# A change to a kernel

A Trainium2 kernel in raw Bass. Each change is traced through the code before it is run; then its result is given, and at the end why.

## The inputs

From the reference program:

~~~python
D_MODEL = 1024
BATCH = 1
SEQ = 512
DEPTH = 1
CTX_LEN = 256
GRID_W = 64
ATTN_HEADS = 8
ATTN_KV_HEADS = 2
ATTN_GROUP = ATTN_HEADS // ATTN_KV_HEADS
HEAD_DIM = 128
ROPE_AXIS_DIM = HEAD_DIM // 2
ROPE_THETA = 10000.0
Q_BLOCK = 128
GDN_HEADS = 8
GDN_DK = 128
GDN_DV = 128
GDN_CHUNK = 64
SHORT_CONV = 3
D_FF = 2816
FFN_CONV = 3
NORM_EPS = 1e-6
ATTN_Q_W = ATTN_HEADS * HEAD_DIM
ATTN_KV_W = ATTN_KV_HEADS * HEAD_DIM
GDN_QK_W = GDN_HEADS * GDN_DK
GDN_V_W = GDN_HEADS * GDN_DV
GDN_CONV_W = 2 * GDN_QK_W + GDN_V_W
IN_SPLITS = (ATTN_KV_W, ATTN_KV_W, GDN_CONV_W, 2 * GDN_HEADS, 2 * GDN_HEADS, ATTN_Q_W, GDN_V_W, 2 * D_MODEL)
CTX_COLS = 2 * ATTN_KV_W + GDN_CONV_W + 4 * GDN_HEADS
IN_COLS = CTX_COLS + ATTN_Q_W + GDN_V_W + 2 * D_MODEL
DEPTH_2 = 2
CHUNK = 64
D_MIX = D_MODEL
POOL_WIDTH = D_MIX // 4
DIFF_WIDTH = D_MIX // 2
GLA_WIDTH = D_MIX // 4
POOL_WINDOWS = (2, 4, 8, 16)
POOL_GROUPS = len(POOL_WINDOWS)
POOL_GDIM = POOL_WIDTH // POOL_GROUPS
EPS = 1e-6
def setup_inputs(seed=0):
    out = dict(first_inputs(seed))
    for name, value in second_inputs(seed + 1).items():
        if name != "x":
            out[name + "_2"] = value
    return out
def setup_inputs(seed=0):
    import zlib
    import numpy as np
    out = dict(_drawn_inputs(seed))
    spreads = {}
    factors = {'q_norm_w': 8.0,
     'k_norm_w': 8.0,
     'gdn_norm_w': 5.855,
     'ffn_conv_b': 4.752,
     'diff_lq2_2': 5.708,
     'gla_b_gate_2': 3.51,
     'gla_norm_g_2': 3.23}
    for name, (base, spread) in spreads.items():
        noise = np.random.default_rng([zlib.crc32(name.encode()), seed]).standard_normal(out[name].shape)
        drawn = base * np.exp(spread * noise) if base else spread * noise
        out[name] = jnp.asarray(drawn.astype(out[name].dtype))
    for name, factor in factors.items():
        out[name] = (out[name] * factor).astype(out[name].dtype)
    return out
~~~

## The kernel

This version passes the check below. Parts that the changes do not touch are left out, as marked.

~~~python
from contextlib import ExitStack, nullcontext
import concourse.bass as bass
import numpy as np
from concourse import mybir
F32 = mybir.dt.float32
F32R = mybir.dt.float32r
ALU = mybir.AluOpType
ACT = mybir.ActivationFunctionType
AX_X = mybir.AxisListType.X
P = 128
D = 1024
KD = D // P
LAT, CTX = 512, 256
TOK = LAT + CTX
TT, TL = TOK // P, LAT // P
EPS = 1e-6
HD = 128
# ... lines 18 to 28 left out
KF2 = FF2 // P
DH2 = 4
GLA_C = 64
NCH = LAT // GLA_C
RING = 4
# ... lines 34 to 39 stand in the diff
def _vec_columns():
    at = 0
    for name, n in (("c", 16), ("b_mod", 48), ("q_norm", 1), ("k_norm", 1), ("conv_qkv", 72),
                    ("gdn_norm", 1), ("ffn_w", 132), ("ffn_b", 44), ("final", 8), ("a_log", 16),
                    ("dt_bias", 16), ("norm1", 16), ("norm2", 16), ("final2", 8), ("diff_norm", 8),
# ... lines 45 to 50 left out
def _table_columns():
    at = 0
    for name, n in (("ones", P), ("ident", P), ("eps", 1), ("sel", 15), ("le", P), ("ge", P), ("lt", P), ("gt", P),
# ... lines 54 to 62 left out
def shape_tables():
    r, c = np.arange(P)[:, None], np.arange(P)[None, :]
    t = np.zeros((P, NTAB), np.float32)
    def put(name, a):
        t[:, TAB[name]:TAB[name] + a.shape[1]] = a
# ... lines 68 to 73 left out
    r32, c32 = r % 32, np.arange(32)[None, :]
    up = [((r32 // b) % 2 == 0) & (c32 // b == r32 // b + 1) for b in (1, 2, 4, 8, 16)]
    lo = [((c32 // b) % 2 == 0) & (r32 // b == c32 // b + 1) for b in (1, 2, 4, 8, 16)]
    put("ident32", (r32 == c32) * 1.0)
    odd = [np.arange(32) // b % 2 == 1 for b in (1, 2, 4, 8, 16)]
    put("one_up", up[0][:, odd[0]] * -1.0)
    put("one_lo", lo[0][:, ~odd[0]] * -1.0)
    put("join_up", np.concatenate([u[:, o] for u, o in zip(up[1:], odd[1:])], 1) * -1.0)
    put("join_lo", np.concatenate([u[:, ~o] for u, o in zip(lo[1:], odd[1:])], 1) * -1.0)
# ... lines 83 to 90 left out
    put("keep", np.broadcast_to((np.arange(LAT) % GLA_C != 0)[None, :] * 1.0, (P, LAT)))
    win = np.array([[POOL_WINDOWS[2 * tile + (p // 64)] for p in range(P)] for tile in range(2)])
    cnt = np.minimum(np.arange(LAT)[None, None, :] + 1, win[:, :, None])
    put("inv_count", (1.0 / cnt).transpose(1, 0, 2).reshape(P, 2 * LAT))
# ... lines 95 to 101 stand in the diff
    ang = np.stack([(row[None, :] * inv[:, None]), (col[None, :] * inv[:, None])]).astype(np.float32)
    ang = np.repeat(ang[:, None], 2, 1).reshape(P, LAT)
    rope = np.concatenate([np.cos(ang), np.sin(ang)], 1).astype(np.float32)
    return t, rope
class Signal:
    def __init__(self, sem):
        self.sem, self.base, self.total = sem, 0, 0
    def one(self):
        self.total += 1
        return self.sem, 1
    def dma(self):
        self.total += 16
        return self.sem, 16
    def at(self, n):
        return self.sem, self.base + n
def build(nc, t_vecs, t_mats, t_tabs, t_rope, t_x, t_w, out):
    with ExitStack() as top:
        signals = {}
        def sig(name):
            if name not in signals:
                signals[name] = Signal(top.enter_context(nc.semaphore(name)))
            return signals[name]
        joint = []
        def stage_block():
            return nullcontext(joint[-1]) if joint else nc.Block()
        def stage_end():
            for s in signals.values():
                s.base = s.total
        taken = {}
        def start_of(shape):
            return ROW if int(np.prod(shape)) >= ROW else 32
        def sb(ctx, name, *shape):
            taken[name] = taken.get(name, 0) + 1
            name = name if taken[name] == 1 else f"{name}_{taken[name]}"
            return ctx.enter_context(nc.sbuf_tensor(name, [P, *shape], F32, align_bytes=start_of(shape)))
        def sbr(ctx, name, *shape):
            taken[name] = taken.get(name, 0) + 1
            name = name if taken[name] == 1 else f"{name}_{taken[name]}"
            return ctx.enter_context(nc.sbuf_tensor(name, [P, *shape], F32R, align_bytes=start_of(shape)))
        def far_pair(ctx, name, *shape):
            taken[name] = taken.get(name, 0) + 1
            return tuple(ctx.enter_context(nc.sbuf_tensor(f"{name}_{part}{taken[name]}", [P, *shape], F32R, side="right",
                                                          align_bytes=ROW))
                         for part in ("hi", "lo"))
        def as_f32(a):
            return a.bitcast(F32)
        mod = sb(top, "mod", 48, 2)
        ring = sb(top, "ring", RING, UNIT)
        w_hi, w_lo = sbr(top, "w_hi", 2, UNIT), sbr(top, "w_lo", 2, UNIT)
        tabs = sb(top, "tabs", NTAB)
        vecs = sb(top, "vecs", NVEC)
        ps = top.enter_context(nc.psum_tensor("ps", [P, 8, 512], F32))
        def vec(name, i=0, n=1):
            return vecs[:, VEC[name] + i:VEC[name] + i + n]
# ... lines 156 to 175 stand in the diff
            for kind, n in (("pin", 2), ("gq", 1), ("gk", 1), ("gr", 2), ("gg", 1), ("dq", DH2), ("dk", DH2),
                            ("gv", 2), ("dv", 4)):
                part[kind] = t_w[f"in2_{layer}"][at_unit:at_unit + n]
                at_unit += n
            by_head = [part[kind][h:h + 1] for h in range(DH2) for kind in ("dk", "dq")]
            t_w = {**t_w, f"in2_{layer}": sum([part["gg"], part["gk"], part["gq"], part["gv"], part["dv"], part["pin"]] +
# ... lines 182 to 188 stand in the diff
        def stream_weights(sp, n_stage, ahead=RING, beyond=0):
            at["stage_end"] = unit_used.base + max(n_stage, 1) - (0 if ahead else 1) + beyond
# ... lines 191 to 218 stand in the diff
                                        as_f32(w_hi[:, slot, 0:width]), ALU.subtract).then_inc(*lo_ok.one())
# ... lines 220 to 230 stand in the diff
            for k in range(nk):
                for wi, xi in ((0, 0), (0, 1), (1, 0)):
                    for a, b in ((0, min(n_tok, LAT)), (LAT, n_tok)):
                        if a < b:
                            mm = nc.tensor.matmul(dst[:, a:b], w[wi][:, k * P:(k + 1) * P],
                                                  src[xi][:, k0 + k, a:b], start=start and k == wi == xi == 0,
                                                  stop=stop and k == nk - 1 and wi == 1)
            return mm
        def product_tok(pe, w, src, dst_of, n_tiles, cols, k0=0, nk=KD, start=True, stop=True):
            for t in range(n_tiles):
                for k in range(nk):
                    for xi, wi in ((0, 0), (0, 1), (1, 0)):
                        mm = nc.tensor.matmul(dst_of(t), src[xi][:, k0 + k, t * P:(t + 1) * P],
                                              w[wi][:, k * cols:(k + 1) * cols],
# ... lines 245 to 417 stand in the diff
            for k in range(KD):
                pe.wait_ge(*low.at(k + first))
                mm = product(pe, tuple(p[:, k * P:(k + 1) * P] for p in w), src, dst, LAT, k0=k, nk=1,
                             start=k == 0, stop=k == KD - 1)
# ... lines 422 to 424 left out
        def stage_attn_inputs(h, q, kk, vtok, spare, t1, rope, q_ss):
            evac = sig("gemm_evac")
            rope_in, sq_ok, ss_ok, root_ok = sig("rope_in"), sig("qk_sq"), sig("qk_ss"), sig("qk_root")
            rs_ok, n_ok, rot_ok = sig("qk_rstd"), sig("qk_normed"), sig("qk_rot")
            cos_ok, sin_ok, done = sig("qk_cos"), sig("qk_sin"), sig("qk_done")
            items = [(kk[:, i, :], TOK, "k_norm") for i in range(KV_HEADS)] + \
                    [(q[:, i, :], LAT, "q_norm") for i in range(HEADS)]
            n_items = len(items)
            with ExitStack() as s:
                sq, root = (spare[:].rearrange("p t n -> p (t n)")[:, a * 2 * TOK:(a + 1) * 2 * TOK]
                            .rearrange("p (b n) -> p b n", b=2) for a in range(2))
                with stage_block() as block:
                    @block.sync
                    def _(sp):
                        sp.dma_start(rope[:], t_rope).then_inc(*rope_in.dma())
                        stream_weights(sp, 1 + n_items)
                    @block.tensor
                    def _(pe):
                        pe.wait_ge(*sig("tabs_rest").at(0))
                        for a in range(2):
                            w = unit(pe)
                            product_tok(pe, w, h, lambda t: ps[:, 2 + t, 0:KV_HEADS * P], TT, KV_HEADS * P, k0=4 * a,
                                        nk=4, start=a == 0, stop=a == 1).then_inc(*unit_used.one())
                        for n in range(n_items + 2):
                            if 0 < n < n_items:
                                w = unit(pe)
                                pe.wait_ge(*evac.at(max(n, 2)))
                                product(pe, w, h, pair(n % 2), items[n][1]).then_inc(*unit_used.one())
                            if 1 <= n <= n_items:
                                i = n - 1
                                pe.wait_ge(*sq_ok.at(i + 1))
# ... lines 456 to 480 left out
                    def _(act):
                        split_hi(act, 0)
                        for n in range(n_items + 1):
                            if n == 1:
# ... lines 485 to 488 left out
                                nc.scalar.copy(vtok, ps[:, 2:2 + TT, 0:KV_HEADS * P]).then_inc(*evac.one())
                            if n < n_items:
# ... lines 491 to 495 left out
                                nc.scalar.activation(sq[:, n % 2, 0:m], pair(n % 2)[:, 0:m],
                                                     ACT.Square).then_inc(*sq_ok.one())
# ... lines 498 to 502 left out
                            if 0 < n <= KV_HEADS:
# ... lines 504 to 506 left out
                                nc.scalar.activation(root[:, i % 2, 0:m], pair(2)[:, 0:m], ACT.Sqrt,
                                                     scale=1.0 / HD, bias=tab("eps", 0, 1)).then_inc(*root_ok.one())
                        act.wait_ge(*ss_ok.at(n_items))
                        nc.scalar.activation(q_ss, ps[:, 4, 0:HEADS * TL], ACT.Sqrt, scale=1.0 / HD,
                                             bias=tab("eps", 0, 1)).then_inc(*root_ok.one())
                    @block.vector
                    def _(dve):
                        for j in range(3):
                            split_lo(dve, j)
                        for n in range(n_items + 2):
# ... lines 517 to 527 left out
                            for i in ((n - 2, n - 1) if n - 1 == KV_HEADS else (n - 1,) if n - 1 > KV_HEADS else
# ... lines 529 to 534 left out
                                dve.wait_ge(*rope_in.at(16))
# ... lines 536 to 542 left out
                    def _(pool):
                        pool.wait_ge(*rope_in.at(16))
                        for i in range(n_items):
# ... lines 546 to 550 left out
                            nc.gpsimd.tensor_tensor(x, x, t1[:, i % 2, :], ALU.add).then_inc(*done.one())
            stage_end()
        def stage_attention(q, kk, vtok, pt, spill, q_scale):
# ... lines 554 to 560 left out
            with ExitStack() as s:
# ... lines 562 to 568 left out
                with stage_block() as block:
                    @block.sync
                    def _(sp):
                        stream_weights(sp, 0)
                        for h in range(HEADS):
                            sp.wait_ge(*o_ok.at(h + 1))
                            sp.dma_start(spill[h], o[:, h % 2, :]).then_inc(*spilled[h % 2].dma())
# ... lines 576 to 634 left out
                    def _(act):
                        def exponentials(i):
# ... lines 637 to 639 left out
                            nc.scalar.activation(pr[:, i % 2, :], pair(i % 2)[:, 0:TOK], ACT.Exp, scale=q_scale[:, i:i + 1],
                                                 bias=nmx[:, i:i + 1],
# ... lines 642 to 659 left out
        def stage_gdn(h, q, kk, v, beta, log_a, o_tok, spill, small):
            sq_ok, ss_ok, root_ok, rs_ok, scaled = (sig("qk_sq"), sig("qk_ss"), sig("qk_root"),
                                                    sig("qk_rstd"), sig("qk_normed"))
            sq, root = (o_tok[:].rearrange("p t n -> p (t n)")[:, a * 2 * TOK:(a + 1) * 2 * TOK]
# ... lines 664 to 667 left out
            spilled, whole_ok = [sig("h_spilled0"), sig("h_spilled1")], sig("h_whole")
# ... lines 669 to 699 left out
            rows_ok, turned, mod_b = sig("mod_rows"), sig("mod_turned"), sig("mod_b")
            rest = t_w["mod_rest"]
# ... lines 702 to 729 left out
            with ExitStack() as s:
                buf = {n: sb(s, "gdn_" + n, G, QUAD * P) for n in ("E", "U", "kd", "bv", "X", "St", "Pt", "O")}
                up, tp, ysb, t64, fac, be, exact = small
# ... lines 733 to 788 left out
                def rest_done(eng, n, k, d):
                    in_bank = [(0, PIECES, 1)] + rest_at[1:] + [REST_END]
                    j = max([i for i, at_ in enumerate(in_bank) if at_[:2] < (n, k) and at_[2] == d], default=-1)
                    if j >= 0:
                        eng.wait_ge(*rows_ok.at(min(j + 1, N_REST)))
                        if j > 1:
                            eng.wait_ge(*mod_b.at(N_REST if j == N_REST else j - 1))
# ... lines 796 to 804 left out
                def rows(m):
# ... lines 806 to 813 left out
                with stage_block() as block:
                    @block.sync
                    def _(sp):
                        stream_weights(sp, GH, ahead=0)
                        for k in range(KD):
                            sp.wait_ge(*whole_ok.at(k + 1))
                            sp.dma_start(spill[k], hw[:, k % 2, :]).then_inc(*spilled[k % 2].dma())
# ... lines 821 to 824 left out
                        for i in range(2 * N_REST):
                            if i >= 4:
                                sp.wait_ge(*rest_used.at(i - 3))
                            sp.dma_start(rest_slot[i % 4], rest[i]).then_inc(*rest_in[i % 4].dma())
# ... lines 829 to 832 left out
                    def _(pool):
# ... lines 834 to 858 left out
                        def add_out(t, g):
# ... lines 860 to 864 left out
                            nc.gpsimd.tensor_tensor(dst, dst, B("O", g), ALU.add).then_inc(*lO.one())
# ... lines 866 to 869 left out
                        for k in range(KD):
                            if k >= 2:
                                pool.wait_ge(*spilled[k % 2].at(16 * (k // 2)))
                            nc.gpsimd.tensor_tensor(hw[:, k % 2, :], as_f32(h[0][:, k, 0:LAT]),
                                                    as_f32(h[1][:, k, 0:LAT]), ALU.add).then_inc(*whole_ok.one())
# ... lines 875 to 878 left out
                        pool.wait_ge(*masks_made.at(3))
                        nc.gpsimd.tensor_tensor(la_lo, log_a[:], as_f32(la_hi), ALU.subtract).then_inc(*la_split.one())
                        pool.wait_ge(*la_split.at(1))
                        nc.gpsimd.memset(t64[:], 0.0).then_inc(*zero_ok.one())
# ... lines 883 to 889 stand in the diff
                            beta_decay(1, g)
                        pool.wait_ge(*unit_used.at(n_items + 1))
                        nc.gpsimd.memset(buf["St"][:], 0.0).then_inc(*zero_ok.one())
                        nc.gpsimd.memset(buf["U"][:], 0.0).then_inc(*zero_ok.one())
# ... lines 894 to 918 left out
                    def _(act):
# ... lines 920 to 940 left out
                        def identity(n, d):
# ... lines 942 to 944 left out
                            nc.scalar.copy(by_head(tp[:, d, :], GH), tab("ident32", 0, B32).unsqueeze(1)
                                           .to_broadcast([P, GH, B32])).then_inc(*aI.one())
# ... lines 947 to 976 left out
                        nc.scalar.copy(gate_rows[0:32, :], pair(2)[0:32, 0:TOK]).then_inc(*gate_evac.one())
# ... lines 978 to 984 left out
                        nc.scalar.activation(gt[:, 2, :], gt[:, 1, :], ACT.Exp, scale=-1.0).then_inc(*ga_ok.one())
                        nc.scalar.activation(gt[:, 5, 0:16], vec("a_log", 0, 16), ACT.Exp).then_inc(*ga_ok.one())
                        act.wait_ge(*ga_ok.at(3))
                        nc.scalar.activation(gt[:, 3, :], gt[:, 2, :], ACT.Ln, bias=1.0).then_inc(*ga_ok.one())
                        for d in range(2):
                            nc.scalar.copy(mask_r[:, d, :], tab("ge" if d else "le")).then_inc(*masks_made.one())
# ... lines 991 to 998 left out
                        for n in range(n_items):
# ... lines 1000 to 1010 left out
                            if 0 <= i < n_unit:
# ... lines 1012 to 1014 left out
                                nc.scalar.activation(root[:, i % 2, 0:width(i)], sum_pair(i)[:, 0:width(i)], ACT.Sqrt,
                                                     bias=tab("eps", 0, 1)).then_inc(*root_ok.one())
                            i = n - 1
                            if 0 <= i < n_unit:
# ... lines 1019 to 1021 left out
                                nc.scalar.activation(sq[:, i % 2, 0:width(i)], dst[i][:, 0:width(i)],
                                                     ACT.Square).then_inc(*sq_ok.one())
                            if n == N_LAST - 1:
# ... lines 1025 to 1028 left out
                                nc.scalar.copy(la_hi, log_a[:]).then_inc(*masks_made.one())
# ... lines 1030 to 1350 left out
                    def _(pe):
# ... lines 1352 to 1360 left out
                        def part(name, g):
# ... lines 1362 to 1499 left out
                        def rest_columns(j):
                            for i, g in enumerate(rest_groups(j)):
                                pe.wait_ge(*rows_ok.at(g + 1))
                                for c in range(2):
                                    at_col = P + 4 * i + 2 * c
# ... lines 1505 to 1576 left out
                        for n in range(n_items):
# ... lines 1578 to 1582 left out
                            for k in range(KD if n >= N_LAST else 0):
                                mm = product(pe, tuple(p[:, k * P:(k + 1) * P] for p in w), h, bank_pair(n), TOK, k0=k,
                                             nk=1, start=k == 0, stop=k == KD - 1)
# ... lines 1586 to 1684 left out
        def stage_gdn_out(h, o_tok, gdn, attn, y, mats, spill_h, spill_attn):
            z_ok, sq_ok, ss_ok, root_ok = sig("z_silu"), sig("o_sq"), sig("o_ss"), sig("o_root")
# ... lines 1687 to 1875 left out
        def stage_project(src, x, nk, gain_of=None, load=None, sums=True, split=None, first_gain=None, arrival=None,
                          scaled_to=None, by_token=False, made=0):
# ... lines 1878 to 1966 left out
                        def high_part(n):
                            act.wait_ge(*done.at(n + 1))
                            nc.scalar.activation(split[0][0][:, n, :], x[:, n, :], ACT.Copy,
                                                 scale=split[1](n)).then_inc(*x_hi.one())
# ... lines 1971 to 1993 left out
                        def low_part(n):
                            dve.wait_ge(*x_hi.at(n + 1))
                            nc.vector.scalar_tensor_tensor(out=split[0][1][:, n, :], in0=x[:, n, :], scalar=split[1](n),
                                                           in1=as_f32(split[0][0][:, n, :]), op0=ALU.mult,
                                                           op1=ALU.subtract).then_inc(*x_lo.one())
# ... lines 1999 to 2192 left out
            def feature(n):
                return n if n < 3 else n - 6
            def bank(n):
                return n if n < 3 else (n - PIN) % 2
# ... lines 2197 to 2581 left out
                        def high_part(k, mixed):
                            act.wait_ge(*mixed)
                            nc.scalar.copy(xs[0][:, k, :], mix[:, k, :]).then_inc(*src_hi.one())
# ... lines 2585 to 2784 left out
                        def low_part(k):
                            dve.wait_ge(*src_hi.at(split_number(k)))
                            nc.vector.tensor_tensor(xs[1][:, k, :], mix[:, k, :], as_f32(xs[0][:, k, :]),
                                                    ALU.subtract).then_inc(*src_lo.one())
# ... lines 2789 to 2832 left out
        def stage_mlp1(z, mid, n_tiles, rstd, sums_of_squares=None):
# ... lines 2834 to 2978 left out
            rstd = sb(s, "rstd", LAT)
# ... lines 2980 to 3026 left out
    def put(name, a, at=0):
        c = VEC[name] + at
        vecs[:a.shape[0], c:c + a.shape[1]] = a
# ... lines 3030 to 3057 left out
    ak, av, qkv, db, da, aq, z, gates = [w[:, o[n]:o[n + 1]] for n in range(8)]
    ga, gd = _units(gates[:, :D]), _units(gates[:, D:])
    pa, pd = _units(i["w_pa"][0]), _units(i["w_pd"][0])
    up = _units(i["w_up"][0])
    mod = _units(i["w_mod"][0], 2 * P, 4)
# ... lines 3063 to 3082 left out
        up, down = _units(i["w_mlp1_2"][l]), _units(i["w_mlp2_2"][l])
        for s, half in enumerate("ab"):
# ... lines 3085 to 3091 left out
    t_w = {}
# ... lines 3093 to 3111 left out
~~~

## The check

Each version is built for the chip and then run in the instruction-level simulator with its race detector on. The run must end, and the outputs must be finite and agree with the reference within bounds. A version can fail by a data race, a semaphore race, a deadlock, NaN or inf, wrong values, a read of memory that it has not written, or a refusal by the build. The simulator fills memory that was never written with NaN and refuses most reads of bytes that still belong to an earlier tile. The race detector takes semaphore waits and drains, with what follows from them, as order. Queue order serves between TensorE's matmuls and transposes, except in the row-tile case below; on another engine it does not order a compute instruction's write after an earlier compute instruction's read, whatever the distance. It also counts as data races, when nothing orders them, two engines on one PSUM bank and 32-partition quadrant, reads included; two matmuls from different row tiles of one tiling mode into one bank and quadrant; and two Pool instructions in which different Q7 cores both read or both write the same 16 partitions, the cores being counted from each operand's start partition. A wait on an engine's compute instruction covers its earlier compute instructions. Most reads of SBUF or PSUM bytes last written under another tensor's name are refused, padding included.

## Change 1, to the kernel above

~~~diff
--- before.py
+++ after.py
@@ -34,6 +34,7 @@
 ROW = 512
 UNIT = 8 * P
 MOD_FIRST = 16
+BUFFERS = 8
 BIG = -1.0e30
 POOL_WINDOWS = (2, 4, 8, 16)
 VEC = {}
@@ -95,7 +96,7 @@
     put("mask_q", np.where(r % 64 == 0, (c < 64) * BIG, 0.0))
     put("mask_k", np.where(r % 64 == 0, (c >= 64) * 1.0, 0.0))
     put("eps", np.full((P, 1), EPS))
-    put("sel", (r % 32 == np.arange(2)[None, :]) * 1.0)
+    put("sel", (r % 32 == np.arange(4)[None, :]) * 1.0)
     tok = np.arange(LAT, dtype=np.float32)
     inv = np.float32(ROPE_THETA) ** (-np.arange(0, 64, 2, dtype=np.float32) / np.float32(64))
     row, col = np.floor(tok / GRID_W), tok % GRID_W
@@ -156,20 +157,13 @@
         def tab(name, i=0, n=P):
             return tabs[:, TAB[name] + i:TAB[name] + i + n]
         ident, ones = tab("ident"), tab("ones")
-        units, whole = [], []
-        def whole_unit(n):
-            return whole[n]
-        def add(name, split=True):
+        units = []
+        def add(name):
             units.extend(t_w[name])
-            whole.extend([not split] * len(t_w[name]))
-        first = [t_w["mod_first"][2 * g + half] for p in range(KD // 2) for g in (p, KD // 2 + p) for half in range(2)]
+        mod_units = [t_w["mod_first"][2 * g + half] for p in range(KD // 2) for g in (p, KD // 2 + p) for half in range(2)]
         av, rest = t_w["attn_in"][0:2], t_w["attn_in"][2:]
-        t_w = {**t_w, "mod_first": first[:-2], "mod_last": first[-2:], "attn_first": rest[0:1], "attn_in": av + rest[1:]}
-        add("mod_first", split=False)
-        add("attn_first")
-        add("mod_last", split=False)
-        add("attn_in")
-        for name in ("gates", "gdn_in", "z", "merge", "out", "up", "down"):
+        t_w = {**t_w, "attn_in": rest[0:1] + av + rest[1:]}
+        for name in ("attn_in", "gates", "gdn_in", "z", "merge", "out", "up", "down"):
             add(name)
         for layer in range(DEPTH2):
             part, at_unit = {}, 0
@@ -182,7 +176,6 @@
                                               by_head + [part["gr"]], [])}
             for name in ("in2", "out2", "mlp1a", "mlp2a", "mlp1b", "mlp2b"):
                 add(f"{name}_{layer}")
-        n_split = [n - sum(whole[:n]) for n in range(len(units))]
         loaded = [top.enter_context(nc.semaphore(f"unit_loaded{s}")) for s in range(RING)]
         unit_used, hi_ok, lo_ok = sig("unit_used"), sig("w_hi_made"), sig("w_lo_made")
         at = {"issued": 0, "used": 0, "hi": 0, "lo": 0}
@@ -191,28 +184,26 @@
             last = min(at["used"] + n_stage + ahead, len(units))
             for n in range(at["issued"], last):
                 m = n - RING
-                if m >= 0 and whole[m]:
-                    sp.wait_ge(unit_used.sem, m + 1)
-                elif m >= 0:
-                    sp.wait_ge(lo_ok.sem, n_split[m] + 1)
+                if m >= 0:
+                    sp.wait_ge(lo_ok.sem, m + 1)
                 w = units[n]
                 sp.dma_start(ring[:, n % RING, 0:w.shape[1]], w).then_inc(loaded[n % RING], 16)
             at["issued"] = last
         def ready_to_split(which, j):
             at[which] = max(at[which], unit_used.base)
-            while at[which] <= min(unit_used.base + j, at["stage_end"]) and at[which] < len(units) and not whole[at[which]]:
+            while at[which] <= min(unit_used.base + j, at["stage_end"]) and at[which] < len(units):
                 n = at[which]
                 at[which] += 1
-                yield n, n_split[n] % 2, units[n].shape[1]
+                yield n, n % 2, units[n].shape[1]
         def split_hi(act, j):
             for n, slot, width in ready_to_split("hi", j):
-                act.wait_ge(loaded[n % RING], 16 * (n // RING + 1))
+                act.wait_ge(loaded[n % RING], 16 * (MOD_FIRST // BUFFERS + n // RING + 1))
                 if n >= 2:
                     act.wait_ge(unit_used.sem, n - 1)
                 nc.scalar.copy(w_hi[:, slot, 0:width], ring[:, n % RING, 0:width]).then_inc(*hi_ok.one())
         def split_lo(dve, j):
             for n, slot, width in ready_to_split("lo", j):
-                dve.wait_ge(hi_ok.sem, n_split[n] + 1)
+                dve.wait_ge(hi_ok.sem, n + 1)
                 if n >= 2:
                     dve.wait_ge(unit_used.sem, n - 1)
                 nc.vector.tensor_tensor(w_lo[:, slot, 0:width], ring[:, n % RING, 0:width],
@@ -220,11 +211,8 @@
         def unit(pe):
             n = at["used"]
             at["used"] += 1
-            if whole[n]:
-                pe.wait_ge(loaded[n % RING], 16 * (n // RING + 1))
-                return ring[:, n % RING, :]
-            pe.wait_ge(lo_ok.sem, n_split[n] + 1)
-            return w_hi[:, n_split[n] % 2, :], w_lo[:, n_split[n] % 2, :]
+            pe.wait_ge(lo_ok.sem, n + 1)
+            return w_hi[:, n % 2, :], w_lo[:, n % 2, :]
         def pair(n):
             return ps[:, 2 * (n % 4):2 * (n % 4) + 2, :].rearrange("p b n -> p (b n)")
         def product(pe, w, src, dst, n_tok, k0=0, nk=KD, start=True, stop=True):
@@ -245,173 +233,219 @@
                                               start=start and k == wi == xi == 0,
                                               stop=stop and k == nk - 1 and xi == 1)
             return mm
-        def mod_rows(pe, half, dst):
-            w = unit(pe)
-            for k in range(4):
-                mm = nc.tensor.matmul(dst[32 * k:32 * k + 32, :], cs[:, 4 * half + k, :],
-                                      w[:, k * 2 * P:(k + 1) * 2 * P], start=half == 0, stop=half == 1)
-            mm.then_inc(*unit_used.one())
         norm_in = [sig(f"norm_in{k}") for k in range(KD)]
         def stage_modulation(x, h, scratch, sq_scratch, spare):
             sq_ok, add_ok, sum_ok, root_ok, rstd_ok = (sig("norm_sq"), sig("o_ss"), sig("norm_sum"), sig("norm_root"),
                                                        sig("norm_rstd"))
-            h_hi, h_whole, h_low = sig("norm_hi"), sig("norm_scaled"), sig("norm_low")
+            xn_ok, whole_ok, whole_dve = sig("x_normed"), sig("merge_gate"), sig("norm_scaled")
+            h_hi, h_low = sig("norm_hi"), sig("norm_low")
             flat = sq_scratch[:].rearrange("p h n -> p (h n)")
             sq = [flat[:, i * TOK:(i + 1) * TOK] for i in range(3)]
             acc, r = flat[:, 3 * TOK:4 * TOK], flat[:, 4 * TOK:4 * TOK + TT]
             landed, tabs_in, silu_c, mod_b = sig("vecs_landed"), sig("tabs_landed"), sig("silu_c"), sig("mod_b")
             tabs_rest, cleared = sig("tabs_rest"), sig("silu_c_zero")
             rows_ok, turned, row_ok = sig("mod_rows"), sig("mod_turned"), sig("gate_turned")
-            rows = scratch[:, :, 0:2 * P]
-            whole = spare[:, 0:2, 0:TOK]
-            n_groups = MOD_FIRST // 2
-            banks = (1, 2, 3, 6, 7)
+            rows = scratch[:, 0:4, 0:2 * P]
+            cs_scale = scratch[:, 7, 0:KD * 32].rearrange("p (k v) -> p k v", v=32)
+            whole = spare[:, 0:4, 0:TOK]
+            n_pairs = KD // 2
+            banks = (2, 3, 6, 7)
             rstd = pair(2)[:, 0:TOK]
             sums = pair(2)[:, 1024 - TT:1024]
             parts = ((0, LAT), (LAT, TOK))
-            def bank(i):
-                return ps[:, banks[i % len(banks)], :]
-            with stage_block() as block:
+            arrival = (0, 1, 4, 2, 5, 3, 6, 7)
+            on_vector = (3, 5, 7)
+            FIRST_AFTER = 13
+            mod_used = sig("pv_done")
+            more_in = [sig("rope_in"), sig("attn_spilled0"), sig("attn_spilled1"), sig("norm_stored")]
+            def bank(p):
+                return ps[:, banks[p], :]
+            s = ExitStack()
+            more = sb(s, "mod_ring", BUFFERS - RING, UNIT)
+            with s, stage_block() as block:
                 @block.sync
                 def _(sp):
                     sp.dma_start(vecs[:], t_vecs).then_inc(*landed.dma())
                     sp.dma_start(tabs[:, 0:NTAB_FIRST], t_tabs[:, 0:NTAB_FIRST]).then_inc(*tabs_in.dma())
                     for k in range(KD // 2, KD):
                         sp.dma_start(x[:, k, :], t_x[k]).then_inc(*norm_in[k].dma())
-                    for n in range(MOD_FIRST + RING):
-                        m = n - RING
-                        if m >= 0 and whole_unit(m):
-                            sp.wait_ge(*unit_used.at(m + 1))
-                        elif m >= 0:
-                            sp.wait_ge(*lo_ok.at(1))
-                        sp.dma_start(ring[:, n % RING, 0:units[n].shape[1]], units[n]).then_inc(loaded[n % RING], 16)
-                        if n == MOD_FIRST:
+                    for j in range(MOD_FIRST):
+                        if j == FIRST_AFTER:
+                            sp.wait_ge(*mod_used.at(BUFFERS + 1))
+                            sp.dma_start(ring[:, 0, 0:units[0].shape[1]], units[0]).then_inc(loaded[0], 16)
+                        if j >= BUFFERS:
+                            sp.wait_ge(*mod_used.at(j - BUFFERS + 1))
+                        if j % BUFFERS < RING:
+                            sp.dma_start(ring[:, j % BUFFERS, :], mod_units[j]).then_inc(loaded[j % BUFFERS], 16)
+                        else:
+                            sp.dma_start(more[:, j % BUFFERS - RING, :],
+                                         mod_units[j]).then_inc(*more_in[j % BUFFERS - RING].dma())
+                    for n in range(1, RING):
+                        sp.wait_ge(*mod_used.at(BUFFERS + n + 1))
+                        sp.dma_start(ring[:, n, 0:units[n].shape[1]], units[n]).then_inc(loaded[n], 16)
+                        if n == 2:
                             sp.dma_start(tabs[:, NTAB_FIRST:], t_tabs[:, NTAB_FIRST:]).then_inc(*tabs_rest.dma())
-                    at["issued"] = MOD_FIRST + RING
+                    at["issued"] = RING
                 @block.gpsimd
                 def _(pool):
                     nc.gpsimd.memset(cs[:], 0.0).then_inc(*cleared.one())
+                    nc.gpsimd.memset(cs_scale, 0.0).then_inc(*cleared.one())
                 @block.scalar
                 def _(act):
-                    def row_copy(i):
-                        act.wait_ge(*unit_used.at(2 * i + 2))
-                        nc.scalar.copy(rows[:, i], bank(i)[:, 0:2 * P]).then_inc(*rows_ok.one())
-                    def h_high_part(k):
+                    def row_copy(p):
+                        act.wait_ge(*mod_used.at(4 * p + 4))
+                        nc.scalar.copy(rows[:, p], bank(p)[:, 0:2 * P]).then_inc(*rows_ok.one())
+                    def whole_part(k):
+                        act.wait_ge(*xn_ok.at(k + 1))
+                        act.wait_ge(*mod_b.at(2 * (k // 2) + 2))
+                        if k > 3:
+                            act.wait_ge(*h_low.at(k - 3))
                         for p, (a, b) in enumerate(parts):
-                            act.wait_ge(*h_whole.at(2 * k + p + 1))
-                            nc.scalar.activation(h[0][:, k, a:b], whole[:, k % 2, a:b], ACT.Identity,
-                                                 bias=mod[:, k, p:p + 1]).then_inc(*h_hi.one())
+                            mm = nc.scalar.activation(whole[:, k % 4, a:b], x[:, k, a:b], ACT.Identity,
+                                                      scale=mod[:, KD + k, p:p + 1], bias=mod[:, k, p:p + 1])
+                        mm.then_inc(*whole_ok.one())
+                    def high_part(k):
+                        if k in on_vector:
+                            act.wait_ge(*whole_dve.at(on_vector.index(k) + 1))
+                        else:
+                            act.wait_ge(*whole_ok.at(k + 1 - sum(i < k for i in on_vector)))
+                        nc.scalar.copy(h[0][:, k, :], whole[:, k % 4, :]).then_inc(*h_hi.one())
                     for k in range(KD // 2):
                         act.dma_start(x[:, k, :], t_x[k]).then_inc(*norm_in[k].dma())
                     act.wait_ge(*landed.at(16))
-                    act.wait_ge(*cleared.at(1))
-                    nc.scalar.activation(cs[:, :, 0:2], vec("c", 0, 16).rearrange("p (k v) -> p k v", v=2),
-                                         ACT.Silu).then_inc(*silu_c.one())
-                    for k in range(KD):
+                    act.wait_ge(*cleared.at(2))
+                    for c, at_col in ((cs, 0), (cs_scale, 2)):
+                        nc.scalar.activation(c[:, :, at_col:at_col + 2],
+                                             vec("c", 0, 16).rearrange("p (k v) -> p k v", v=2),
+                                             ACT.Silu).then_inc(*silu_c.one())
+                    for j, k in enumerate(arrival):
                         act.wait_ge(*norm_in[k].at(16))
-                        if k > 3:
-                            act.wait_ge(*add_ok.at(k - 3))
-                        nc.scalar.activation(sq[k % 3] if k else acc, x[:, k, :], ACT.Square).then_inc(*sq_ok.one())
-                        if k in (5, 7):
-                            row_copy((k - 5) // 2)
+                        if j > 3:
+                            act.wait_ge(*add_ok.at(j - 3))
+                        nc.scalar.activation(sq[j % 3] if j else acc, x[:, k, :], ACT.Square).then_inc(*sq_ok.one())
                     act.wait_ge(*sum_ok.at(1))
                     nc.scalar.activation(r, sums, ACT.Sqrt, scale=1.0 / D, bias=tab("eps", 0, 1)).then_inc(*root_ok.one())
-                    for i in range(2, n_groups, 2):
-                        row_copy(i)
-                        if i == n_groups - 2:
-                            at["hi"] = at["stage_end"] = MOD_FIRST - 2
-                            split_hi(act, MOD_FIRST - 2)
-                        h_high_part(i - 2)
-                        row_copy(i + 1)
-                        h_high_part(i - 1)
-                    for k in (KD - 2, KD - 1):
-                        h_high_part(k)
+                    row_copy(0)
+                    for p in range(n_pairs):
+                        if p == 1:
+                            at["stage_end"] = 0
+                            split_hi(act, 0)
+                        if p == 2:
+                            row_copy(3)
+                        whole_part(2 * p)
+                        high_part(2 * p)
+                        if p < 2:
+                            row_copy(p + 1)
+                        if 2 * p + 1 not in on_vector:
+                            whole_part(2 * p + 1)
+                        high_part(2 * p + 1)
                 @block.tensor
                 def _(pe):
-                    def mod_columns(i):
-                        pe.wait_ge(*rows_ok.at(i + 1))
+                    def group(j):
+                        slot = j % BUFFERS
+                        if slot < RING:
+                            pe.wait_ge(loaded[slot], 16 * (j // BUFFERS + 1))
+                            w = ring[:, slot, :]
+                        else:
+                            pe.wait_ge(*more_in[slot - RING].at(16 * (j // BUFFERS + 1)))
+                            w = more[:, slot - RING, :]
+                        stationary, half = (cs, cs_scale)[j // 2 % 2], j % 2
+                        for k in range(4):
+                            mm = nc.tensor.matmul(bank(j // 4)[32 * k:32 * k + 32, 0:2 * P], stationary[:, 4 * half + k, :],
+                                                  w[:, k * 2 * P:(k + 1) * 2 * P], start=j % 4 == 0, stop=j % 4 == 3)
+                        mm.then_inc(*mod_used.one())
+                    def mod_columns(p):
+                        pe.wait_ge(*rows_ok.at(p + 1))
                         for c in range(2):
-                            mm = nc.tensor.matmul(bank(i)[:, 2 * P + 2 * c:2 * P + 2 * c + 2],
-                                                  rows[:, i, c * P:(c + 1) * P], tab("sel", 0, 2), start=True, stop=True)
+                            mm = nc.tensor.matmul(bank(p)[:, 2 * P + 4 * c:2 * P + 4 * c + 4],
+                                                  rows[:, p, c * P:(c + 1) * P], tab("sel", 0, 4), start=True, stop=True)
                         mm.then_inc(*turned.one())
-                    pe.wait_ge(*silu_c.at(1))
+                    def feature(k):
+                        pe.wait_ge(*h_low.at(k + 1))
+                        return product(pe, tuple(p[:, k * P:(k + 1) * P] for p in w), h, pair(0), TOK, k0=k, nk=1,
+                                       start=k == 0, stop=k == KD - 1)
+                    pe.wait_ge(*silu_c.at(2))
                     pe.wait_ge(*tabs_in.at(16))
-                    for i in range(n_groups):
-                        if i >= len(banks):
-                            pe.wait_ge(*rows_ok.at(i - len(banks) + 1))
-                            pe.wait_ge(*mod_b.at(2 * ((i - len(banks)) // 2) + 2))
-                        if i == n_groups - 1:
-                            at["used"] = MOD_FIRST - 1
-                        for half in range(2):
-                            mod_rows(pe, half, bank(i)[:, 0:2 * P])
-                        if i in (2, 3):
-                            mod_columns(i - 2)
-                        if i == 3:
+                    for j in range(MOD_FIRST):
+                        group(j)
+                        if j == 0:
                             pe.wait_ge(*add_ok.at(KD - 1))
                             for t in range(TT):
                                 mm = nc.tensor.matmul(sums[:, t:t + 1], acc[:, t * P:(t + 1) * P], ones[:, 0:1],
                                                       start=True, stop=True)
                             mm.then_inc(*sum_ok.one())
+                        if j == 1:
                             pe.wait_ge(*rstd_ok.at(1))
                             for t in range(TT):
                                 mm = nc.tensor.matmul(rstd[:, t * P:(t + 1) * P], r[:, t:t + 1].to_broadcast([P, P]),
                                                       ident, start=True, stop=True)
                             mm.then_inc(*row_ok.one())
-                        if i == 4:
-                            mod_columns(2)
-                        if i > 3:
-                            mod_columns(i - 1)
-                    mod_columns(n_groups - 1)
-                    at["used"] = MOD_FIRST - 2
-                    w = unit(pe)
-                    at["used"] = MOD_FIRST + 1
-                    for k in range(KD):
-                        pe.wait_ge(*h_low.at(k + 1))
-                        mm = product(pe, tuple(p[:, k * P:(k + 1) * P] for p in w), h, pair(0), TOK, k0=k, nk=1,
-                                     start=k == 0, stop=k == KD - 1)
+                        if j in (4, 8, 12):
+                            mod_columns(j // 4 - 1)
+                        if j == 13:
+                            w = unit(pe)
+                            feature(0)
+                    feature(1)
+                    mod_columns(n_pairs - 1)
+                    for k in range(2, KD):
+                        mm = feature(k)
                     mm.then_inc(*unit_used.one())
                 @block.vector
                 def _(dve):
+                    def normed(k):
+                        nc.vector.tensor_tensor(x[:, k, :], x[:, k, :], rstd, ALU.mult).then_inc(*xn_ok.one())
                     def bias(p):
-                        for i, m in ((2 * p, 2 * p), (2 * p + 1, KD + 2 * p)):
-                            dve.wait_ge(*turned.at(i + 1))
+                        dve.wait_ge(*turned.at(p + 1))
+                        columns = bank(p)[:, 2 * P:2 * P + 8].rearrange("p (c v) -> p c v", v=4)
+                        for part in range(2):
+                            m = part * KD + 2 * p
                             nc.vector.scalar_tensor_tensor(
-                                out=mod[:, m:m + 2, :], in0=bank(i)[:, 2 * P:2 * P + 4].rearrange("p (j v) -> p j v", v=2),
-                                scalar=float(i % 2), in1=vec("b_mod", m, 2).unsqueeze(2).to_broadcast([P, 2, 2]),
+                                out=mod[:, m:m + 2, :], in0=columns[:, :, 2 * part:2 * part + 2], scalar=float(part),
+                                in1=vec("b_mod", m, 2).unsqueeze(2).to_broadcast([P, 2, 2]),
                                 op0=ALU.add, op1=ALU.add).then_inc(*mod_b.one())
-                        dve.wait_ge(*mod_b.at(2 * p + 2))
-                    def h_whole_part(k):
-                        if k > 1:
-                            dve.wait_ge(*h_low.at(k - 1))
+                    def whole_part(k):
+                        dve.wait_ge(*mod_b.at(2 * (k // 2) + 2))
+                        dve.wait_ge(*xn_ok.at(k + 1))
                         for p, (a, b) in enumerate(parts):
-                            nc.vector.scalar_tensor_tensor(out=whole[:, k % 2, a:b], in0=x[:, k, a:b],
-                                                           scalar=mod[:, KD + k, p:p + 1], in1=rstd[:, a:b],
-                                                           op0=ALU.mult, op1=ALU.mult).then_inc(*h_whole.one())
-                    def h_low_part(k):
-                        dve.wait_ge(*h_hi.at(2 * k + 2))
-                        for p, (a, b) in enumerate(parts):
-                            mm = nc.vector.scalar_tensor_tensor(out=h[1][:, k, a:b], in0=whole[:, k % 2, a:b],
-                                                                scalar=mod[:, k, p:p + 1], in1=as_f32(h[0][:, k, a:b]),
-                                                                op0=ALU.add, op1=ALU.subtract)
-                        mm.then_inc(*h_low.one())
-                    for k in range(1, KD):
-                        dve.wait_ge(*sq_ok.at(k + 1))
-                        if k > 1:
-                            dve.wait_ge(*add_ok.at(k - 1))
-                        nc.vector.tensor_tensor(acc, acc, sq[k % 3], ALU.add).then_inc(*add_ok.one())
+                            mm = nc.vector.tensor_scalar(whole[:, k % 4, a:b], x[:, k, a:b], mod[:, KD + k, p:p + 1],
+                                                         mod[:, k, p:p + 1], ALU.mult, ALU.add)
+                        mm.then_inc(*whole_dve.one())
+                    def low_part(k):
+                        dve.wait_ge(*h_hi.at(k + 1))
+                        nc.vector.tensor_tensor(h[1][:, k, :], whole[:, k % 4, :], as_f32(h[0][:, k, :]),
+                                                ALU.subtract).then_inc(*h_low.one())
+                    for j in range(1, KD):
+                        dve.wait_ge(*sq_ok.at(j + 1))
+                        if j > 1:
+                            dve.wait_ge(*add_ok.at(j - 1))
+                        nc.vector.tensor_tensor(acc, acc, sq[j % 3], ALU.add).then_inc(*add_ok.one())
                     dve.wait_ge(*root_ok.at(1))
                     nc.vector.reciprocal(r, r).then_inc(*rstd_ok.one())
                     dve.wait_ge(*row_ok.at(1))
-                    for k in range(KD):
-                        if k % 2 == 0:
-                            bias(k // 2)
-                        h_whole_part(k)
-                        if k > 0:
-                            h_low_part(k - 1)
-                        if k == 5:
-                            at["lo"] = MOD_FIRST - 2
-                            split_lo(dve, MOD_FIRST - 2)
-                    h_low_part(KD - 1)
+                    normed(0)
+                    normed(1)
+                    normed(2)
+                    bias(0)
+                    normed(3)
+                    normed(4)
+                    low_part(0)
+                    bias(1)
+                    normed(5)
+                    low_part(1)
+                    split_lo(dve, 0)
+                    whole_part(3)
+                    low_part(2)
+                    normed(6)
+                    bias(2)
+                    low_part(3)
+                    normed(7)
+                    whole_part(5)
+                    bias(3)
+                    low_part(4)
+                    whole_part(7)
+                    low_part(5)
+                    low_part(6)
+                    low_part(7)
             stage_end()
         def product_of_norm(pe, w, src, dst, first=1, sums_of_squares=None):
             low = sig("norm_low")
@@ -883,7 +917,7 @@
                         nc.gpsimd.memset(first_u, 0.0).then_inc(*zero_ok.one())
                         for g in range(G):
                             beta_decay(0, g)
-                        pool.wait_ge(lo_ok.sem, n_split[unit_used.base + n_items] + 1)
+                        pool.wait_ge(lo_ok.sem, unit_used.base + n_items + 1)
                         for g in range(G):
                             decay_operand(1, g)
                         for g in range(G):
~~~

### Trace

1. The hunks in order.
- `BUFFERS = 8` is new.
- `sel` gets four columns in place of two.
- The unit list loses the modulation units, `whole` and `n_split`; `mod_units` stands apart.
- The ring waits are renumbered, and the load wait gains `MOD_FIRST // BUFFERS`.
- `mod_rows` goes. `stage_modulation` is rewritten: a second ring `more`, `cs_scale`, banks 2, 3, 6, 7, four slots of `whole`, an in-place norm of `x`, and borrowed signals `pv_done`, `rope_in`, `attn_spilled0/1`, `norm_stored`, `merge_gate`.
- One GDN wait drops `n_split`.

2. `sel`: the table gives it 15 columns, so four fit. `tab("sel", 0, 4)` starts where the old two-column read started. Columns 0 and 1 keep their values, so two-column readers see no change.

3. Do the `loaded` counts agree? Slot 0 receives j=0, j=8, then unit 0: 16, 32, 48. `split_hi` for n=0 waits for 16*(2+0+1)=48. Unit 1 in slot 1 follows j=1 and j=9, also 48; unit 4 in slot 0 gives 64. PE waits for 16*(j//8+1): 16 for j=0, 32 for j=8. Load j=8 issues after `mod_used` 1, and unit 0 after `mod_used` 9, so group 8 has read the slot. Units 1, 2, 3 wait for 10, 11, 12. One load per semaphore is outstanding, so full counts cannot be met by another load. In `more`, j=4 and j=12 share `rope_in`: j=12 waits for `mod_used` 5. Each ends at 32, and `stage_end` sets `base` to that; the printed later wait `rope_in.at(16)` becomes 48. This closes.

4. Unit numbering: the stage consumes unit 0, formerly `attn_first`, and increments `unit_used` once, so base is 1. `attn_in` is rest[0], both `av`, then the others. The next stage takes units 1 and 2 for `vtok`, as its loop of two requires. Its `stream_weights` starts at issued=4, and n=4 waits for `lo_ok` 1. With base 1, `split_hi(act, 0)` takes unit 1, slot 1. `at["stage_end"] = 0` is set in the scalar body before the vector body is traced. The GDN wait base+n_items+1 is the old split index with no whole units subtracted. Counts agree.

5. Modulation arithmetic. Unit j is 4p+2*part+half. `(cs, cs_scale)[j // 2 % 2]` puts shift in rows 0, 1 and scale in rows 2, 3 of each 32-row group. `start` is at j%4==0 and `stop` at 3, and every matmul writes all 32 rows of its quadrant, so the other operand's zeros add harmlessly. `mod_columns` sums four quadrants into columns 256+4c to 259+4c. Does its `start=True` destroy an open sum? The Trainium skill's PSUM page says it clears bits over the whole bank, not data; `rows_ok` p+1 shows that bank's group is already copied out. `bias(p)` reads view (c, v), columns 0:2 for m=2p and 2:4 for m=8+2p, adding 1 only for scale. Values agree with the old pairing.

6. `cs_scale` takes scratch plane 7, elements 0 to 255; `rows` takes planes 0 to 3. The old code indexed `rows` up to plane 7 with 256 columns, so the extent exists. Pool clears it, ACT waits for `cleared.at(2)`, and PE waits for `silu_c.at(2)`. Every byte is written before use.

7. PSUM sharing: features use banks 0 and 1, rstd and sums use 4 and 5, modulation uses 2, 3, 6, 7. ACT reads bank p after `mod_used` 4p+4; PE returns after `rows_ok` p+1; DVE reads after `turned` p+1. PE writes rstd only after `rstd_ok`, itself after ACT's read of sums through `root_ok`. No pair of engines remains unordered on one bank.

8. Is there a circular wait? PE j=0 needs only the seven adds; j=1 needs the reciprocal. ACT `row_copy(0)` needs groups 0 to 3. PE j=4 turns row 0, and DVE `bias(0)` frees ACT's features 0 and 1. `row_copy(1)` needs eight groups; PE j=8 needs that copy. `split_hi` needs unit 0, issued after nine groups. DVE reaches `split_lo` after `low_part(1)`, which ACT has fed before `split_hi`. PE j=13 needs `lo_ok` 1 and `h_low` 1, both then available. `row_copy(2)` precedes ACT's wait for vector feature 3, and DVE makes that feature after `split_lo`. `row_copy(3)` needs 16 groups, reachable after `feature(0)`. `bias(3)` needs PE's last turn, which needs `h_low` 2 and `rows_ok` 4. ACT's last features need `mod_b` 8 and `whole_dve` 3, produced without waiting for feature 6 or 7. The chain ends.

9. Reuse of `whole`. ACT feature 4 overwrites slot 0 after `h_low` 1; feature 6 overwrites slot 2 after `h_low` 3. DVE `whole_part(5)` overwrites slot 1, read by DVE `low_part(1)`: does a wait cover that read? It waits for `mod_b` 6, incremented by `bias(2)`, which follows `low_part(1)` on DVE, so the wait covers it. `whole_part(7)` waits for `mod_b` 8, from `bias(3)`, later than `low_part(3)`. ACT reads are covered through the earlier `h_hi` waits. `whole_ok` counts 1, 2, 3, 4, 5 for k=0, 1, 2, 4, 6; `high_part` computes 4 for k=4 and 5 for k=6. These agree.

10. In-place `x`: DVE writes after `row_ok`, and has already waited for all eight `sq_ok`, so ACT's squares and the loads precede. Consumers wait for `xn_ok` k+1; the vector order is 0 through 7. The square ring uses acc, 1, 2, 0, 1; j=4 waits for one add. Does a later stage want raw `x`? The old stage left it intact. The callers are left out; `stage_project` takes a `load` argument, but no printed line settles it.

11. Operands: `normed` and `bias` each read one PSUM tensor; `tensor_scalar` has two F32 mod pointers. `more` adds 16 KiB inside a stack that exits after its block. The total and the extent of `spare[:, 0:4]` rest on left-out declarations. The attention stage views its `spare` over 3072 elements, which equals four slots of 768, though identity of the two buffers is not printed.

12. Weighing: no fault follows from the printed lines. The riskiest new access is the DVE overwrite of `whole` slots 1 and 3, closed by `dve.wait_ge(*mod_b.at(2 * (k // 2) + 2))`. Raw `x` afterwards, and space, remain unprinted risks. The forecast is a pass.

Verdict before the run: it passes the check (chance of passing: 77 in 100).

### Result

The version failed with a semaphore race.

~~~text
SemaphoreRace: PE (I-260) waits for semaphore $135 rope_in >= 32, which can be met by SP (I-75) (incremented it to 32) and also by SP (I-419) (incremented it to 48): on hardware the wait may pass after either.
~~~

## Trying a fix

PE (I-260) waits for `rope_in` >= 32 before group 12, whose modulation load is SP (I-75). SP (I-419), which brings the same semaphore to 48, is the rope load `sp.dma_start(rope[:], t_rope)` of `stage_attn_inputs`. The last wait in the SP body of `stage_modulation` is `mod_used.at(BUFFERS + n + 1)` with n=3, count 12, given by group 11. SP can then issue the rope load while group 12's load is still in flight and PE has not passed its wait. Borrowing `rope_in` in `more_in` set this off; the new base of 32 orders nothing. The repair tried here puts the rope load after PE's wait. Waiting for all 16 groups at the end of the SP body does so, and covers the last waits on the other three borrowed signals too.

~~~diff
--- before.py
+++ after.py
@@ -286,4 +286,5 @@
                         if n == 2:
                             sp.dma_start(tabs[:, NTAB_FIRST:], t_tabs[:, NTAB_FIRST:]).then_inc(*tabs_rest.dma())
+                    sp.wait_ge(*mod_used.at(MOD_FIRST))
                     at["issued"] = RING
                 @block.gpsimd
~~~

PE increments `mod_used` for group 12 after passing its `rope_in` wait, so SP's wait for 16 orders the increment to 48 behind it. No deadlock should follow: every load PE needs for groups 0 to 15, unit 0 and the rest of the tables included, is issued before this wait. All 16 groups also end their reads of `more` before SP moves on. Later readers of raw `x`, space and left-out uses of borrowed signals remain the main risks. Chance of passing: 77 in 100.

The patched version passed the check.

The run confirms that the wait cures the fault; the patched version was not run on a chip. For the reported race it orders more than needed: `mod_used` 13 proves that PE has passed its wait for `rope_in` 32, while 16 also holds the rope load behind groups 13 to 15 and `feature(0)`. The printed `attn_spilled0` and `attn_spilled1` spills in `stage_attention` wait for `o_ok` anyway. The later use of `norm_stored` is not printed, so whether it needs the count of 16 cannot be read here. No run tested the extra three counts alone.

## Why change 1 failed

The rule behind the message: where two increments can each meet a wait, the uncounted one must be ordered after that wait or after the increments it counts. Before the change, the printed modulation stage did not use `rope_in`, and its weight loads signalled on `loaded` alone. Its SP body also ended its loads with a wait for `unit_used` 16, which the sixteenth group of modulation matmuls gave, so the rope load came after all of those groups. The change dropped that order when it borrowed `rope_in`.

A run on a chip could go wrong: the Trainium skill's DMA page says that increments of two transfers in flight can together fill a count before the earlier one has landed. PE could then read a partly loaded `more` slot.

The trace in hindsight. Step 3 went wrong: "One load per semaphore is outstanding, so full counts cannot be met by another load." It ordered j=12 behind j=4 but did not order the following user of the borrowed semaphore. It named `rope_in.at(16)` becoming 48 and checked only that total, not whether the increment to 48 could arrive while PE still waited for 32.

The printed code showed it: the rope load is the first SP line of its stage, with no wait of its own. `stage_end` only changes Python counters, and `stage_block` can return a null context, so neither by itself supplies a barrier. Step 12's "no fault follows from the printed lines" was therefore false as well. It ranked a buffer overwrite as the riskiest access and left out semaphore reuse across stages.

To carry over. When a change borrows a semaphore that a later stage increments, check that the later increment comes only after every earlier wait on that semaphore has passed, or after the increments that those waits count; matching totals are not enough.
